# A change to a kernel

A Trainium2 kernel in raw Bass. Each change is traced through the code before it is run; then its result is given, and at the end why.

## The inputs

From the reference program:

~~~python
D_MODEL = 2048
BATCH = 1
SEQ = 512
DEPTH = 1
DEC_BATCH = 1
DEC_SEQ = 64
PAST_LEN = 512
CHUNK = 64
LEFT_CHUNKS = 8
ATT_WINDOW = LEFT_CHUNKS * CHUNK
BAND = ATT_WINDOW + CHUNK
D_ATT = D_MODEL // 2
D_SSM = D_MODEL - D_ATT
HEAD_DIM = 64
N_ATT_HEADS = D_ATT // HEAD_DIM
REL_CLIP = 2 * CHUNK
SSM_GROUP = 16
N_SSM_GROUPS = D_SSM // SSM_GROUP
SSM_STATE = 64
PEER_HEADS = 8
PEER_TOPK = 16
N_KEYS = 128
N_EXPERTS = N_KEYS * N_KEYS
PEER_DKEY = 256
PEER_DHALF = PEER_DKEY // 2
PEER_BLOCK = 128
DN_ALPHA = (2.0 * DEPTH) ** 0.25
DN_BETA = (8.0 * DEPTH) ** -0.25
LN_EPS = 1e-5
RMS_EPS = 1e-6
kernel_name = 'hybrid_stream_encoder_chunkattn_s5_peer_step'
~~~

The reference program's inputs, by name, type and shape:

~~~text
x_prompt: float32 [1, 512, 2048]
x_sample: float32 [1, 64, 2048]
cache_attn_k: float32 [1, 1, 512, 16, 64]
cache_attn_v: float32 [1, 1, 512, 16, 64]
state_ssm_re: float32 [1, 1, 64, 64]
state_ssm_im: float32 [1, 1, 64, 64]
w_in: float32 [1, 2048, 4096]
rel_bias: float32 [1, 16, 257]
norm_attn_g: float32 [1, 1024]
ssm_a_re: float32 [1, 64, 64]
ssm_a_im: float32 [1, 64, 64]
ssm_log_dt: float32 [1, 64]
ssm_b_re: float32 [1, 64, 64, 16]
ssm_b_im: float32 [1, 64, 64, 16]
ssm_c_re: float32 [1, 64, 16, 64]
ssm_c_im: float32 [1, 64, 16, 64]
ssm_d: float32 [1, 64, 16]
ssm_glu_w: float32 [1, 64, 16, 16]
ssm_glu_b: float32 [1, 64, 16]
norm_ssm_g: float32 [1, 1024]
w_out: float32 [1, 2048, 2048]
ln1_g: float32 [1, 2048]
ln1_b: float32 [1, 2048]
peer_wq: float32 [1, 2048, 2048]
peer_keys: float32 [1, 8, 2, 128, 128]
peer_u: float32 [1, 16384, 2048]
peer_v: float32 [1, 16384, 2048]
ln2_g: float32 [1, 2048]
ln2_b: float32 [1, 2048]
~~~

## The kernel

This version passes the check below. Parts that the changes do not touch are left out, as marked.

~~~python
import math
from contextlib import ExitStack
import numpy as np
import concourse.bass as bass
from concourse import mybir
F32 = mybir.dt.float32
U32 = mybir.dt.uint32
ALU = mybir.AluOpType
ACT = mybir.ActivationFunctionType
AX = mybir.AxisListType
P = 128
D = 2048
KT = D // P
TP, TS = 512, 64
T = TP + TS
CH = 64
H, DH = 16, 64
NPAIR = H // 2
REL = 128
EXT = 6 * P
BW = TP + P
GRP, SG, SN = 64, 16, 64
SL = 8
GP = GRP // 2
NW = SL + 1
PH, TOPK, NKEY = 8, 16, 128
KK = PH * TOPK
NA = TS + P
NB = T - NA
CA, CB = NA // SL, NB // SL
CSMP = TS // SL
TILES = [(TS, P), (0, TS), (NA, P), (NA + P, P), (NA + 2 * P, P)]
STEPS = [KK, KK // 2, KK, KK, KK]
NT = len(TILES)
MIXCOL = [P, 0, NA, NA + P, NA + 2 * P]
NGA = 2
NGU = 3
D0 = TILES[NGU][0]
NSD = T - D0
EB = 128
EC = 16
EAHEAD = 32
NE = 2 * KK
ALPHA = 2.0 ** 0.25
LN_EPS, RMS_EPS = 1e-5, 1e-6
NEG = -1e30
LOWEST = -3.0e38
HIGHEST = 3.0e38
MAGIC = 12582912.0
# ... lines 50 to 52 left out
PI_IN = 3.1415925
W_U, W_Q, W_K, W_V, W_MIX, W_WQ = 0, 8, 16, 24, 32, 48
N_UA, N_VA, N_KA, N_QA = 0, 8, 16, 24
N_UB = [48, 49, 66, 67, 68, 69, 70, 71]
N_MA, N_WA = 32, 50
N_VB, N_KB, N_QB = 72, 80, 88
N_MB, N_WB = 96, 112
NSLAB = 128
DEALT = [0, 0, 5, 8, 10, 13, 16, 18, 21, 24, 26, 29]
NDEALT = len(DEALT)
def slab_weight(n):
    for first, w, count in ((N_UA, W_U, 8), (N_VA, W_V, 8), (N_KA, W_K, 8), (N_QA, W_Q, 8), (N_MA, W_MIX, 16), (N_WA, W_WQ, 16), (N_VB, W_V, 8),
                            (N_KB, W_K, 8), (N_QB, W_Q, 8), (N_MB, W_MIX, 16), (N_WB, W_WQ, 16)):
        if first <= n < first + count:
            return w + n - first
    return W_U + N_UB.index(n)
ROWS = ([("u", 0, s) for s in range(STEPS[0])] + [("u", 1, s) for s in range(STEPS[1])]
# ... lines 70 to 78 left out
NR = len(ROWS)
SLOT_FROM = [0, 0, TOPK, TOPK, STEPS[0] + 6, R_U2 + 16]
def ring():
    held = [None] * len(SLOT_FROM)
    turns = [0] * len(SLOT_FROM)
    out = []
    for i in range(NR):
        free = [j for j in range(len(SLOT_FROM)) if i >= SLOT_FROM[j]]
        j = min(free, key=lambda j: (-1 if held[j] is None else held[j], j))
        turns[j] += 1
        out.append((j, turns[j], held[j]))
        held[j] = i
    return out
PLACE = ring()
PARTS = [(0, 0, KK), (1, 0, KK // 2), (2, 0, KK // 2), (2, KK // 2, KK // 2)]
FIRST, LAST = [p[:2] for p in PARTS], [(t, lo + n) for t, lo, n in PARTS]
NACT = len(PARTS)
UNITS_A = [u for m in range(NPAIR) for u in ((m, 0, -1), (m, 0, 0), (m, 1, 0))]
UNITS_B = [(m, hh, j) for m in range(NPAIR) for j in (1, 2, 3) for hh in range(2)]
UNITS = UNITS_A + UNITS_B
NUA, NUB = len(UNITS_A), len(UNITS_B)
PER = {0: 3, 1: 6}
class Chain:
    def __init__(self, eng, sem):
        self.eng, self.sem, self.n = eng, sem, 0
    def __call__(self, ins):
        ins.then_inc(self.sem, 1)
        self.n += 1
        self.eng.wait_ge(self.sem, self.n)
    def zero(self):
        if self.n:
            self.eng.sem_clear(self.sem)
        self.n = 0
def build(nc, a, o):
    ctx = ExitStack()
    with ctx:
        sem = lambda name: ctx.enter_context(nc.semaphore(name))
        arena = ctx.enter_context(nc.sbuf_tensor("arena", [P, 53120], F32))
        low = ctx.enter_context(nc.psum_tensor("low", [P, 2048], F32))
        acc = ctx.enter_context(nc.psum_tensor("acc", [P, 2048], F32))
        L = [low[:, 512 * j:512 * j + 512] for j in range(4)]
        def at(off, n, parts=P):
            return arena[0:parts, off:off + n]
        CONST, GWO, FO, WO, KO, VO, VSO, XO = 0, 768, 1792, 6656, 10752, 15360, 18432, 19456
        H1, H2, H3, H4, H5, H6, H7, H8 = 25600, 28672, 31744, 34880, 35904, 38080, 42176, 44224
# ... lines 124 to 131 left out
        GW = at(GWO, 1024).rearrange("p (m n) -> p m n", m=8)
# ... lines 133 to 135 left out
        kT = at(KO, 8 * T).rearrange("p (m t) -> p m t", m=8)
        vA = at(VO, 8 * NA).rearrange("p (m t) -> p m t", m=8)
        vB = at(VO, 8 * NB).rearrange("p (m t) -> p m t", m=8)
        qA = at(46848, 8 * NA).rearrange("p (m t) -> p m t", m=8)
# ... lines 140 to 157 left out
        GT = [at(FO + 2208 + 256 * j, 256) for j in range(4)]
        KE = [at(FO + 3232 + 256 * j, 256, SG) for j in range(2)]
# ... lines 160 to 165 left out
        relb = at(KO, 257, H)
        ext = at(KO + 320, EXT, H)
        zer = at(KO + 1100, 896)
        tm = [at(49408 + 512 * i, 512).rearrange("p (g h) -> p g h", g=GP) for i in range(4)]
        VsP = at(VSO, 8 * P)
        VsS = at(48384, 8 * P)
        cK = [at(VO + 1536 + 512 * j, 512) for j in range(2)]
        cV = [at(50944 + 512 * j, 512).rearrange("p (k n) -> p k n", k=4) for j in range(2)]
        MbA = [at(H3 + 256 * j, 256).rearrange("p (h c) -> p h c", h=2) for j in range(2)]
        MbS = [at(H3 + 512 + T * j, T) for j in range(2)]
        dgA = [at(H3 + 2560 + 128 * j, 128) for j in range(2)]
        StA = [at(H6 + 576 * j, 576) for j in range(2)]
        PTA = [at(H2 + 1024 + 640 * j, 640) for j in range(2)]
        qS = at(FO + 3744, 8 * P).rearrange("p (m t) -> p m t", m=8)
        MbB = [at(XO + 1280 * j, 1280).rearrange("p (h c) -> p h c", h=2) for j in range(2)]
        dgB = [at(XO + 2560 + 128 * j, 128) for j in range(2)]
        StB = [at(XO + 2816 + 512 * j, 512) for j in range(2)]
        PTB = [at(XO + 3840 + 512 * j, 512) for j in range(2)]
        VsB = [at(XO + 4864 + 384 * j, 384) for j in range(2)]
        st = [at(XO + 5632 + 4 * j, 4) for j in range(2)]
        stA = [at(H3 + 2816 + 4 * j, 4) for j in range(2)]
        yA = at(49408, 8 * NA)
        tokA = at(50944, 8 * NA).rearrange("p (m t) -> p m t", m=8)
        gtA = at(H7, 8 * NA)
        sqA = at(39872, 8 * NA)
        rsA = [at(41408 + NA * j, NA) for j in range(2)]
        yB = at(H2, 8 * NB)
# ... lines 193 to 232 left out
        uscrA = nc.dram_tensor("u_scratch_a", [1024, SL, CA], F32).ap()
        uscrB = nc.dram_tensor("u_scratch_b", [1024, SL, CB], F32).ap()
        yscrA = nc.dram_tensor("y_scratch_a", [1024, SL, CA], F32).ap()
        yscrB = nc.dram_tensor("y_scratch_b", [1024, SL, CB], F32).ap()
        kext = nc.dram_tensor("kernel_scratch", [GRP, SG, 15 * SG], F32).ap()
        tscr = nc.dram_tensor("toeplitz_scratch", [GP, P, 2, P], F32).ap()
        cscr = nc.dram_tensor("c_scratch", [GP, P, 2, P], F32).ap()
        gscr = nc.dram_tensor("g_scratch", [GP, P, 2 * P], F32).ap()
        escr = nc.dram_tensor("distance_scratch", [H, EXT], F32).ap()
        mscr = nc.dram_tensor("bias_scratch", [H, P, BW], F32).ap()
        x1scr = nc.dram_tensor("x1_scratch", [NT, P, D], F32).ap()
        vscr = nc.dram_tensor("v_scratch", [2, P, D], F32).ap()
        ascr = nc.dram_tensor("expert_scratch", [EB * P * NSD, 1], F32).ap()
# ... lines 246 to 260 left out
        t_made = [sem(f"t_made{j}") for j in range(2)]
        h_ready = sem("h_ready")
        y_in = [sem(f"y_in{j}") for j in range(8)]
        y_done, y_out, y_stored, y_moved = (
            [sem(f"{n}_{g}") for g in "ab"] for n in ("y_done", "y_out", "y_stored", "y_moved"))
        kv_out, outs = sem("kv_out"), sem("outputs_stored")
        a_in = [sem(f"a_in{j}") for j in range(2)]
        vt_done, vt_out = sem("vt_done"), sem("vt_out")
        sc_done, mn_ready, ex_done, p_ready, pt_done, pt_out, o_done, o_out = (
            sem(n) for n in ("sc_done", "mn_ready", "ex_done", "p_ready", "pt_done", "pt_out", "o_done", "o_out"))
        gw_ready, yd_ready, gelu_done, gate_done, sig_done, gated = (
            sem(n) for n in ("gw_ready", "yd_ready", "gelu_done", "gate_done", "sig_done", "ssm_gated"))
        sq_ready, sq_used, rt_done, rs_used, cat_ready = (
# ... lines 274 to 294 left out
        block = ctx.enter_context(nc.Block())
        def toeplitz(eng, hf):
            pairs = slice(GP // 2 * hf, GP // 2 * hf + GP // 2)
            for b in range(2):
                eng.wait_ge(ke_stored[b], 16 * 8 * (hf + 1))
            for k in range(SL):
                for g2 in range(2):
                    eng.dma_start(tscr.rearrange("a (k h) g n -> g k h a n", k=SL)[g2, k][:, pairs, :],
                                   kext.rearrange("(a g) h n -> g h a n", g=2)[g2, :, pairs, k * SG:k * SG + P]
                                   ).then_inc(t_made[hf], 16)
        @block.sync
        def _(sp):
            def weights(first, count):
                for n in range(first, first + count):
                    if n >= 2:
                        sp.wait_ge(slab_done, n - 1)
                    sp.dma_start(wring[n % 2].rearrange("p k c -> p (k c)"), a["w"][slab_weight(n)]
                                 ).then_inc(w_in[n % 2], 16)
            def ca_store(g):
                sp.wait_ge(ca_built, g + 1)
                sp.dma_start(cscr[g], CAz[g % 4][:, :, SG:NW * SG]).then_inc(ca_stored[g % 4], 16)
            def gt_store(g):
                sp.wait_ge(gt_ready, g + 1)
                sp.dma_start(gscr[g], GT[g % 4]).then_inc(gt_stored[g % 4], 16)
            def y_tables(group, g):
                if g >= 8:
                    sp.wait_ge(y_done[group], g - 7)
                sp.wait_ge(t_made[g // 16], 16 * 16)
                sp.dma_start(Tt[g % 8].rearrange("p g n -> p (g n)"), tscr[g].rearrange("p g n -> p (g n)")
                             ).then_inc(y_in[g % 8], 16)
                sp.dma_start(CAy[g % 8], cscr[g]).then_inc(y_in[g % 8], 16)
            def pair_in(group, m):
                b = m % 2
                if m >= 2:
                    sp.wait_ge(o_done, (0, NUA)[group] + PER[group] * (m - 1))
                if group == 0:
                    sp.dma_start(cK[b], a["ck"][m]).then_inc(a_in[b], 16)
                    sp.dma_start(cV[b].rearrange("p k n -> p (k n)"), a["cv"][m]).then_inc(a_in[b], 16)
                    for hh in range(2):
                        sp.dma_start(MbS[b][64 * hh:64 * hh + 64], mscr[2 * m + hh, 0:TS, 0:T]).then_inc(a_in[b], 16)
                    sp.dma_start(MbA[b], mscr[2 * m:2 * m + 2].rearrange("h p c -> p h c")[:, :, TP:BW]
                                 ).then_inc(a_in[b], 16)
                else:
                    sp.dma_start(MbB[b], mscr[2 * m:2 * m + 2].rearrange("h p c -> p h c")).then_inc(a_in[b], 16)
            def tokens(t, xin):
                t0, n = TILES[t]
                for r0 in range(0, P, n):
                    sp.dma_start(xin[r0:r0 + n], a["x_tok"][t0:t0 + n, :]).then_inc(xt_in, 16)
# ... lines 343 to 367 left out
            weights(N_QA + 1, 1)
            sp.wait_ge(mscr_made, 16)
            for i in range(6):
                for g in range(8 + 4 * i, 12 + 4 * i):
                    y_tables(0, g)
                weights(N_QA + 2 + i, 1)
                if i < 2:
                    pair_in(0, i)
            sp.wait_ge(y_out[0], 2)
            for t in range(SL):
                sp.dma_start(yscrA.rearrange("(g h) s c -> s h g c", h=SG)[t],
                             U8A[t * SG:(t + 1) * SG]).then_inc(y_stored[0], 16)
            sp.wait_ge(slab_out, N_VA + 8)
            sp.dma_start(o["v_t"].rearrange("(m p) t -> p m t", p=P)[:, :, 0:NA], vA).then_inc(kv_out, 16)
            for m in range(2, NPAIR):
                pair_in(0, m)
            weights(N_MA, 2)
            sp.wait_ge(cat_ready, 2)
            sp.wait_ge(kv_out, 16)
            sp.dma_start(lngA, a["ln1_g"].partition_broadcast(P)).then_inc(ln_in, 16)
            sp.dma_start(lnbA, a["ln1_b"].partition_broadcast(P)).then_inc(ln_in, 16)
# ... lines 389 to 400 left out
            def g_table(g):
                if g >= 8:
                    sp.wait_ge(s_done, GP + g - 7)
                sp.dma_start(GTb[g % 8], gscr[g]).then_inc(g_in[g % 8], 16)
# ... lines 405 to 425 left out
            sp.wait_ge(slab_out, N_QB)
            sp.dma_start(o["k_t"].rearrange("(m p) t -> p m t", p=P), kT).then_inc(kv_out, 16)
            sp.dma_start(o["v_t"].rearrange("(m p) t -> p m t", p=P)[:, :, NA:T], vB).then_inc(kv_out, 16)
            sp.wait_ge(slab_done, N_QB + 8)
# ... lines 430 to 444 left out
            def experts_in(j):
                if j >= 4:
                    sp.wait_ge(ud_used, j - 3)
                sp.dma_start(ud[j % 4].rearrange("p k e -> p (k e)"), a["ut"][j]).then_inc(ud_in[j % 4], 16)
            def products_out(j):
                sp.wait_ge(a_out, j + 1)
                sp.dma_start(ascr.rearrange("(j p t) o -> j p (t o)", p=P, t=NSD)[j], astg[j % 4]
                             ).then_inc(a_st[j % 4], 16)
            def early_sums():
                sp.wait_ge(idx_ready, PH + NT - 1)
                sp.wait_ge(v_stored, 32)
                sp.dma_start(x1f[0], x1scr[0]).then_inc(early_in, 16)
                sp.dma_start(vsum[0], vscr[0]).then_inc(early_in, 16)
                sp.dma_start(x1f[1][0:TS], x1scr[1, 0:TS, :]).then_inc(early_in, 16)
                sp.dma_start(vsum[1][0:TS], vscr[1, 0:TS, :]).then_inc(early_in, 16)
                sp.dma_start(vsum[2][0:TS], vscr[1, TS:P, :]).then_inc(early_in, 16)
            for j in range(EB):
                experts_in(j)
# ... lines 463 to 530 left out
            def e_products(e):
                q = e // EC
                if e % EC == 0 and q >= 4:
                    pool.wait_ge(act_ready, NACT + q - 3)
                pool.indirect_dma_start(
                    out=dots[:, 3 * KK + e:3 * KK + e + 1], out_offset=None, in_=ascr,
                    in_offset=bass.IndirectOffsetOnAxis(ap=idxe[:, e:e + 1], axis=0)).then_inc(e_got[q % 4], 16)
            def sum_store(k):
                pool.wait_ge(staged, k + 1)
                pool.dma_start(vscr[k], vstage).then_inc(v_stored, 16)
# ... lines 541 to 557 left out
        def _(act):
# ... lines 559 to 574 left out
            nc.scalar.activation(cosv, tb, ACT.Sin).then_inc(trig, 1)
            def out_of(n, dst, src, scale=None):
                act.wait_ge(slab_done, n + 1)
                if scale is None:
                    nc.scalar.copy(dst, src).then_inc(slab_out, 1)
                else:
                    nc.scalar.activation(dst, src, ACT.Copy, scale=scale).then_inc(slab_out, 1)
            def u_out(n, m, dst, width):
                out_of(n, dst[:, m], L[n % 2][:, 0:width].rearrange("p (c s) -> p s c", s=SL))
            def u_store(group, uP, uscr, count, lo, hi_, part):
                act.wait_ge(slab_out, count)
                act.dma_start(uscr.rearrange("(m p) s c -> p m (s c)", p=P)[:, lo:hi_],
                              uP[:, lo:hi_].rearrange("p m s c -> p m (s c)")).then_inc(u_stored[group][part], 16)
            def u_move(group, uscr, U8, lo, hi_, part):
                act.wait_ge(u_stored[group][part], 16)
                for k in range(SL):
                    act.dma_start(U8[k * SG:(k + 1) * SG, 8 * lo:8 * hi_],
                                  uscr.rearrange("(g h) s c -> s h g c", h=SG)[SL - 1 - k][:, 8 * lo:8 * hi_]
                                  ).then_inc(u_moved[group], 16)
            for m in range(4):
                u_out(N_UA + m, m, uPA, NA)
# ... lines 596 to 602 left out
            def g_out(g):
                act.wait_ge(gtr, g + 1)
                if g >= 4:
                    act.wait_ge(s_done, g - 3)
                    act.wait_ge(gt_stored[g % 4], 16 * (g // 4))
                nc.scalar.copy(GT[g % 4], gtp[g % 2]).then_inc(gt_ready, 1)
            def state_out(g):
                act.wait_ge(s_done, g + 1)
                nc.scalar.copy(HsA[:, :, g, 1:CA + 1],
                               L[2 + g % 2][:, 0:2 * CA].rearrange("p (r c) -> p r c", r=2)
                               ).then_inc(s_out, 1)
# ... lines 614 to 637 left out
            nc.scalar.copy(VsP, acc[:, 0:1024])
            nc.scalar.copy(VsS[0:TS], acc[0:TS, 1024:2048]).then_inc(vt_out, 1)
            for i in range(5, 8):
                k_last(i)
            def q_out(i):
                n = N_QA + i
                act.wait_ge(slab_done, n + 1)
                for hh in range(2):
                    h64 = slice(64 * hh, 64 * hh + 64)
                    nc.scalar.activation(qS[h64, i, h64], L[n % 2][h64, 0:TS], ACT.Copy, scale=DH ** -0.5)
                nc.scalar.activation(qA[:, i], L[n % 2][:, 0:NA], ACT.Copy, scale=DH ** -0.5).then_inc(slab_out, 1)
            act.wait_ge(zero_done, 2)
            for b in range(2):
# ... lines 651 to 656 left out
                                             "p (g c) -> p g c", c=CA))
                ins.then_inc(y_out[0], 1)
                q_out(4 * b + 3)
            def exp(u):
                b = u < NUA
                rows, keys = shape(u)
                S, stat = (StB, StA)[b][u % 2], (st, stA)[b][u % 2]
                act.wait_ge(mn_ready, u + 1)
                nc.scalar.activation(S[0:rows, 0:keys], S[0:rows, 0:keys], ACT.Exp, bias=stat[0:rows, 0:1],
                                     scale=-1.0, accum_out=stat[0:rows, 1:2]).then_inc(ex_done, 1)
            def shape(u):
                j = UNITS[u][2]
                return (P, T) if j < 0 else (P, P * (j + 1))
            def p_out(u):
                rows, keys = shape(u)
                PT = (PTB, PTA)[u < NUA][u % 2]
                act.wait_ge(pt_done, u + 1)
                if u >= 2:
                    act.wait_ge(o_done, u - 1)
                if keys == T:
                    nc.scalar.copy(PT[:, 0:TP], L[2])
                    nc.scalar.copy(PT[0:TS, TP:TP + P], L[1][0:TS, 0:P]).then_inc(pt_out, 1)
                else:
                    nc.scalar.copy(PT[:, 0:keys], L[2][:, 0:keys]).then_inc(pt_out, 1)
            def o_copy(group, m):
                act.wait_ge(o_done, (0, NUA)[group] + PER[group] * (m + 1))
                if group == 0:
                    src = L[(3, 0)[m % 2]]
                    for hh in range(2):
                        h64 = slice(64 * hh, 64 * hh + 64)
                        nc.scalar.copy(qA[h64, m, 0:TS], src[h64, h64])
                    nc.scalar.copy(qA[:, m, TS:NA], src[:, P:2 * P]).then_inc(o_out, 1)
                else:
                    nc.scalar.copy(qB[:, m, :], L[3][:, 0:NB]).then_inc(o_out, 1)
            exp(0)
            for u in range(NUA):
                if u + 1 < NUA:
                    exp(u + 1)
                p_out(u)
                if u % 3 == 0 and u:
                    o_copy(0, u // 3 - 1)
            o_copy(0, NPAIR - 1)
            act.wait_ge(consts_in, 16 * 8)
            act.wait_ge(o_out, NPAIR)
            nc.scalar.activation(sqA, qA.rearrange("p m t -> p (m t)"), ACT.Square).then_inc(sq_ready, 1)
            act.wait_ge(yd_ready, 1)
            nc.scalar.activation(yA, yA, ACT.Gelu).then_inc(gelu_done, 1)
# ... lines 704 to 714 left out
            def slabs_out(first, count, dst, width):
                for i in range(count):
                    out_of(first + i, dst[:, i, :], L[(first + i) % 2][:, 0:width])
            def ln1_stats(t):
                act.wait_ge(var_ready, t + 1)
                nc.scalar.activation(lnr[:, 0:1], bna[:, 1:2], ACT.Sqrt, bias=eps_ln).then_inc(sd_ready, 1)
            def ln1_out(t):
                t0, n = TILES[t]
                ab, base, banks = (catA, 0, L[2:4]) if t < NGA else (catB, NA, L[0:2])
                for c in range(4):
                    act.wait_ge(x1t_done, 4 * t + c + 1)
                    nc.scalar.copy(half(ab, c)[:, :, t0 - base:t0 - base + n],
                                   banks[c % 2].rearrange("p (q t) -> p q t", q=4)[:, :, 0:n]).then_inc(x1t_out, 1)
                act.dma_start(x1scr[t], x1s[t]).then_inc(x1_stored, 16)
            def scores(t):
                src = acc if t < NGA else low
                if t == NGA:
                    act.wait_ge(x1_stored, 16 * NT)
                for c in range(4):
                    act.wait_ge(score_done, 4 * t + (4 if t == 1 else c + 1))
                    ins = nc.scalar.copy(scored[t][:, 512 * c:512 * c + 512], src[:, 512 * c:512 * c + 512])
                ins.then_inc(score_out, 1)
            def gates(t):
                act.wait_ge(gx, t + 1)
                nc.scalar.activation(rowg[t], rowg[t], ACT.Exp).then_inc(ge, 1)
            def activated(k):
                t, lo, n = PARTS[k]
                act.wait_ge(dots_ready, k + 1)
                if k:
                    act.wait_ge(wts_ready, min(k, NGU))
                nc.scalar.activation(gl[:, lo:lo + n], dots[:, t * KK + lo:t * KK + lo + n], ACT.Gelu
                                     ).then_inc(act_ready, 1)
            def chunk(q):
                act.wait_ge(e_got[q % 4], 16 * EC * (q // 4 + 1))
                act.wait_ge(wts_ready, max(NACT, NACT + q - 7))
                nc.scalar.activation(gl[:, EC * (q % 8):EC * (q % 8) + EC],
                                     dots[:, 3 * KK + EC * q:3 * KK + EC * q + EC], ACT.Gelu).then_inc(act_ready, 1)
            def products(lo, hi_):
                for j in range(lo, hi_):
                    act.wait_ge(ud_used, j + 1)
                    if j >= 4:
                        act.wait_ge(a_st[j % 4], 16 * (j // 4))
                    nc.scalar.copy(astg[j % 4], L[j % 4][:, 0:NSD]).then_inc(a_out, 1)
            def ln2(k, t):
                n = TILES[t][1]
                act.wait_ge(var2, k + 1)
                nc.scalar.activation(lnr[0:n, 0:1], bna[0:n, 1:2], ACT.Sqrt, bias=eps_ln[0:n]).then_inc(sd2, 1)
            def mixed_a(first):
                for i in range(16):
                    act.wait_ge(slab_done, first + i + 1)
                    src = L[(first + i) % 2]
                    nc.scalar.copy(mixA[:, i, 0:TS], src[:, 0:TS])
                    nc.scalar.copy(mixA[:, i, TS:TS + NA], src[:, 0:NA]).then_inc(slab_out, 1)
            def even_out(t):
                act.wait_ge(used, R_V3 + KK * (t - NGU) + KK - 1)
                nc.scalar.copy(x1f[t], acc[:, :]).then_inc(halved, 1)
            mixed_a(N_MA)
            ln1_stats(0)
# ... lines 773 to 780 left out
            act.wait_ge(score_out, 2)
            nc.scalar.copy(acc[:, :], x1s[0]).then_inc(placed, 1)
            act.wait_ge(x1_ready, 2)
            for q in range(2, 8):
# ... lines 785 to 838 left out
            def v_out(m):
                act.wait_ge(vt_done, m + 2)
                if m >= 2:
                    act.wait_ge(o_done, NUA + 6 * (m - 1))
                nc.scalar.copy(VsB[m % 2], L[2][:, 0:NB]).then_inc(vt_out, 1)
            v_out(0)
# ... lines 845 to 858 left out
            o_copy(1, NPAIR - 1)
            act.wait_ge(o_out, 2 * NPAIR)
            for m in range(8):
                act.wait_ge(sq_used, 10 + max(m - 1, 0))
# ... lines 863 to 909 left out
        def _(dve):
# ... lines 911 to 957 left out
            def times(dr, di, ar, ai, br, bi):
                link(tt(ta, ar, br, ALU.mult))
                link(tt(tb, ai, bi, ALU.mult))
                link(tt(dr, ta, tb, ALU.subtract))
                link(tt(ta, ar, bi, ALU.mult))
                link(tt(tb, ai, br, ALU.mult))
                link(tt(di, ta, tb, ALU.add))
# ... lines 965 to 972 left out
            def g_build(g):
                wv = lambda t: t[:, g, 0:SL].unsqueeze(1).unsqueeze(3).to_broadcast([P, 2, SL, SG])
                bv = lambda t: t[:, :, g, :].unsqueeze(2).to_broadcast([P, 2, SL, SG])
                if g >= 2:
                    dve.wait_ge(k_done, g - 1)
                tt(tD[0], wv(Wr), bv(BrBi), ALU.mult)
                link(tt(tD[1], wv(Wi), bv(NBiBr), ALU.mult))
                link(tt(Gb[g % 2], tD[0], tD[1], ALU.add))
                dve.sem_inc(g_built, 1)
                link.zero()
# ... lines 983 to 1005 left out
            def carried(Hs, b):
                full = [P, 2, GP, 8]
                sP, sQ = (scan[q].rearrange("p (r g k) -> p r g k", r=2, g=GP) for q in range(2))
                e = Hs[:, :, :, 8 * b:8 * b + 1].to_broadcast(full)
                dst = Hs[:, :, :, 8 * b + 1:8 * b + 9]
                link(tt(sP, e, Mp[:, 0].unsqueeze(1).to_broadcast(full), ALU.mult))
                link(tt(sQ, e, Mp[:, 1].unsqueeze(1).to_broadcast(full), ALU.mult))
                link(tt(dst, dst, sP, ALU.add))
                link(tt(dst[:, 0], dst[:, 0], sQ[:, 1], ALU.subtract))
                link(tt(dst[:, 1], dst[:, 1], sQ[:, 0], ALU.add))
# ... lines 1016 to 1031 left out
                         glw[:, m, :].unsqueeze(1).to_broadcast([P, 8, SG]),
                         blk.rearrange("p (g k) -> p g k", g=8), ALU.mult)
            ins.then_inc(gw_ready, 1)
            def front(u):
                m, hh, j = UNITS[u]
                A = u < NUA
                b = m % 2
                Mb = (MbB, MbA)[A][b]
                S, stat = (StB, StA)[A][u % 2], (st, stA)[A][u % 2]
                if u in (0, NUA) or UNITS[u - 1][0] != m:
                    dve.wait_ge(a_in[b], 80 * (m // 2 + 1) if A else 80 * 4 + 16 * (m // 2 + 1))
                    link(nc.vector.memset(Mb[0:CH, :, P - CH:P] if A else Mb[0:CH, :, BW - CH:BW], NEG))
                dve.wait_ge(sc_done, u + 1)
                if u >= 2:
                    dve.wait_ge(pt_done, u - 1)
                if j < 0:
                    rows, keys, bias = P, T, MbS[b]
                elif j == 0:
                    rows, keys, bias = P, P, Mb[:, hh, :]
                else:
                    rows, keys, bias = P, P * (j + 1), Mb[:, hh, TP - P * j:BW]
                src = acc[0:rows, 1024 * (u % 2):1024 * (u % 2) + keys] if A else L[u % 2][:, 0:keys]
                nc.vector.tensor_tensor_reduce(S[0:rows, 0:keys], src, bias, -1.0, HIGHEST, ALU.add, ALU.min,
                                               accum_out=stat[0:rows, 0:1]).then_inc(mn_ready, 1)
            def back(u):
                A = u < NUA
                rows = P
                stat, dg = (st, stA)[A][u % 2], (dgB, dgA)[A][u % 2]
                dve.wait_ge(ex_done, u + 1)
                link(nc.vector.reciprocal(stat[0:rows, 2:3], stat[0:rows, 1:2]))
                ts_(dg[0:rows, 0:rows], ident[0:rows, 0:rows], stat[0:rows, 2:3], None, ALU.mult).then_inc(p_ready, 1)
            front(0)
            for u in range(NUA):
                if u + 1 < NUA:
                    front(u + 1)
                back(u)
                if u == 16:
                    dve.wait_ge(y_moved[0], 16)
                    for m in range(8):
                        ym = yA[:, NA * m:NA * m + NA]
                        ins = stt(ym, uPA[:, m].rearrange("p s c -> p (s c)"), dvec[:, m:m + 1], ym, ALU.mult, ALU.add)
# ... lines 1073 to 1087 left out
            ins.then_inc(cat_ready, 1)
            def ln1(t, xin, xhat, lng, lnb, src, between):
                n = TILES[t][1]
                dve.wait_ge(xt_in, 16 * (1, 3, 6, 6, 6)[t])
                dve.wait_ge(ln_in, 32 if t < NGA else 64)
                dve.wait_ge(mt_done, t + 1)
                stt(xhat, xin, ALPHA, src[:, :], ALU.mult, ALU.add).then_inc(res_ready, 1)
                dve.wait_ge(res_ready, t + 1)
                if t == 0:
# ... lines 1097 to 1110 left out
            def top16(v, ix, x, x2):
                link(nc.vector.max(v[:, 0:8], x))
                link(nc.vector.max_index(ix[:, 0:8], v[:, 0:8], x))
                link(nc.vector.match_replace(x2, v[:, 0:8], x, LOWEST))
                link(nc.vector.max(v[:, 8:16], x2))
                link(nc.vector.max_index(ix[:, 8:16], v[:, 8:16], x2))
            def head(t, h):
                for c in range(2):
                    top16(hv[:, 16 * c:16 * c + 16], hi[:, 16 * c:16 * c + 16],
                          scored[t][:, 256 * h + P * c:256 * h + P * c + P], sh2[:, P * c:P * c + P])
                link(nc.vector.tensor_copy(i12[:, :, h, :], hi.rearrange("p (c k) -> p c k", c=2)))
                cd = cand.rearrange("p (a b) -> p a b", a=TOPK)
                link(tt(cd, hv[:, 0:16].unsqueeze(2).to_broadcast([P, TOPK, TOPK]),
                        hv[:, 16:32].unsqueeze(1).to_broadcast([P, TOPK, TOPK]), ALU.add))
                top16(topv[:, h, :], topp[:, 16 * h:16 * h + 16], cand, cand2)
                link.zero()
# ... lines 1127 to 1155 left out
            def logits(t):
                tt(rowg[t].rearrange("p (h k) -> p h k", h=PH), topv, topv[:, :, 0:1].to_broadcast([P, PH, TOPK]),
                   ALU.subtract).then_inc(gx, 1)
                dve.wait_ge(gx, t + 1)
# ... lines 1160 to 1176 left out
            def gate(t):
                rv = rowg[t].rearrange("p (h k) -> p h k", h=PH)
                dve.wait_ge(ge, t + 1)
                link(nc.vector.reduce_sum(hs8, rv, AX.X))
                link(nc.vector.reciprocal(hs8, hs8))
                link(tt(wts[:, t * KK:(t + 1) * KK].rearrange("p (h k) -> p h k", h=PH), rv,
                        hs8.unsqueeze(2).to_broadcast([P, PH, TOPK]), ALU.mult))
                if STEPS[t] < KK:
                    link(nc.vector.tensor_copy(wts[TS:P, t * KK:t * KK + STEPS[t]],
                                               wts[TS:P, t * KK + STEPS[t]:(t + 1) * KK]))
                link.zero()
            def weighted(k):
                t, lo, n = PARTS[k]
                dve.wait_ge(act_ready, k + 1)
                wv_ = wts[:, t * KK + lo:t * KK + lo + n]
                link(tt(wv_, wv_, gl[:, lo:lo + n], ALU.mult))
                dve.sem_inc(wts_ready, 1)
            def weighted_chunk(q):
                dve.wait_ge(act_ready, NACT + q + 1)
                wv_ = wts[:, 3 * KK + EC * q:3 * KK + EC * q + EC]
                link(tt(wv_, wv_, gl[:, EC * (q % 8):EC * (q % 8) + EC], ALU.mult))
                dve.sem_inc(wts_ready, 1)
            def place(t, src):
                link(nc.vector.tensor_copy(acc[:, :], src))
                dve.sem_inc(placed, 1)
# ... lines 1202 to 1250 left out
            def rows(n=1):
                for _ in range(n):
                    at_row[0] += 1
                    one_row(next(order))
            def rows_to(i):
                rows(i - at_row[0])
# ... lines 1257 to 1388 left out
        def _(pe):
            mm = nc.tensor.matmul
            def slab(n, rhs, width, between=None):
                pe.wait_ge(w_in[n % 2], 16 * (n // 2 + 1))
                if n >= 2:
                    pe.wait_ge(slab_out, n - 1)
                for k in range(KT):
                    ins = mm(L[n % 2][:, 0:width], wring[n % 2][:, k, :], rhs(k), start=k == 0, stop=k == KT - 1)
                    if k == KT - 1:
                        ins.then_inc(slab_done, 1)
                    elif between:
                        between(k)
# ... lines 1401 to 1405 left out
            def g_turn(g):
                pe.wait_ge(g_built, g + 1)
                if g >= 2:
                    pe.wait_ge(gt_ready, g - 1)
                for r in range(2):
                    ins = nc.tensor.transpose(gtp[g % 2][:, P * r:P * r + P],
                                              Gb[g % 2][:, r].rearrange("p k h -> p (k h)"), ident)
                ins.then_inc(gtr, 1)
            hf = lambda g2: slice(64 * g2, 64 * g2 + 64)
            def state_in(g):
                pe.wait_ge(gt_ready, g + 1)
                pe.wait_ge(u_moved[0], 16 * SL * 2)
                if g >= 2:
                    pe.wait_ge(s_out, g - 1)
                for r in range(2):
                    for g2 in range(2):
                        ins = mm(L[2 + g % 2][hf(g2), CA * r:CA * r + CA], GT[g % 4][:, P * r + 64 * g2:P * r + 64 * g2 + 64],
                                 U8A[:, 2 * g + g2, :], start=True, stop=True)
                ins.then_inc(s_done, 1)
# ... lines 1425 to 1455 left out
            pe.wait_ge(h_ready, 1)
            def y_pair(group, g, dst, U8, Hs, width):
                pe.wait_ge(y_in[g % 8], 32 * (g // 8 + 1 + 4 * group))
                for g2 in range(2):
                    d = dst[g2]
                    mm(d, Tt[g % 8][:, g2, :], U8[:, 2 * g + g2, :], start=True, stop=False)
                    for r in range(2):
                        ins = mm(d, CAy[g % 8][hf(g2), r, :], Hs[hf(g2), r, g, 0:width], start=False, stop=r == 1)
                ins.then_inc(y_done[group], 1)
            def y_first(g):
                c0 = 512 * (g // 16) + CA * (g % 16)
                y_pair(0, g, [acc[:, 1024 * g2 + c0:1024 * g2 + c0 + CA] for g2 in range(2)], U8A, HsA, CA)
            def four(first):
                def between(k):
                    if k % 4 == 0:
                        y_first(first + k // 4)
                return between
            for i in range(8):
                slab(N_QA + i, xa, NA, four(4 * i))
            pe.wait_ge(y_out[0], 2)
            def score(u):
                m, hh, j = UNITS[u]
                A = u < NUA
                b = m % 2
                if u in (0, NUA) or UNITS[u - 1][0] != m:
                    pe.wait_ge(a_in[b], 80 * (m // 2 + 1) if A else 80 * 4 + 16 * (m // 2 + 1))
                if u >= 2:
                    pe.wait_ge(mn_ready, u - 1)
                if j < 0:
                    sc = acc[:, 1024 * (u % 2):1024 * (u % 2) + T]
                    mm(sc[:, 0:TP], qS[:, m, :], cK[b], start=True, stop=True)
                    ins = mm(sc[:, TP:T], qS[:, m, :], kT[:, m, 0:TS], start=True, stop=True)
                elif j == 0:
                    ins = mm(acc[:, 1024 * (u % 2):1024 * (u % 2) + P], qA[hf(hh), m, TS:NA], kT[hf(hh), m, TS:NA],
                             start=True, stop=True)
                else:
                    n = P * (j + 1)
                    ins = mm(L[u % 2][:, 0:n], qB[hf(hh), m, P * (j - 1):P * j], kT[hf(hh), m, TS:TS + n],
                             start=True, stop=True)
                ins.then_inc(sc_done, 1)
            def turn(u):
                j = UNITS[u][2]
                S, dg = ((StB, StA)[u < NUA][u % 2], (dgB, dgA)[u < NUA][u % 2])
                pe.wait_ge(p_ready, u + 1)
                if u:
                    pe.wait_ge(pt_out, u)
                if j < 0:
                    for k in range(4):
                        mm(L[2][:, P * k:P * k + P], S[:, P * k:P * k + P], dg, start=True, stop=True)
                    ins = mm(L[1][0:TS, 0:P], S[:, TP:T], dg, start=True, stop=True)
                else:
                    for k in range(j + 1):
                        ins = mm(L[2][:, P * k:P * k + P], S[:, P * k:P * k + P], dg, start=True, stop=True)
                ins.then_inc(pt_done, 1)
            def values(u):
                m, hh, j = UNITS[u]
                A = u < NUA
                b = m % 2
                PT = (PTB, PTA)[A][u % 2]
                pe.wait_ge(pt_out, u + 1)
                if u in (0, NUA) or UNITS[u - 1][0] != m:
                    pair = m if A else NPAIR + m
                    if A and m >= 2:
                        pe.wait_ge(o_out, m - 1)
                    if not A:
                        pe.wait_ge(o_out, pair)
                        pe.wait_ge(vt_out, m + 2)
                own = P * m + 64 * hh
                if j < 0:
                    d = L[(3, 0)[m % 2]][:, 0:P]
                    for k in range(4):
                        mm(d, cV[b][:, k, :], PT[:, P * k:P * k + P], start=k == 0, stop=False)
                    ins = mm(d, VsS[0:TS, own:own + P], PT[0:TS, TP:TP + P], start=False, stop=True)
                else:
                    d = L[(3, 0)[m % 2]][hf(hh), P:2 * P] if A else L[3][hf(hh), P * (j - 1):P * j]
                    for k in range(j + 1):
                        vs = VsP[:, own:own + 64] if k == 0 else VsB[b][:, P * (k - 1) + 64 * hh:P * (k - 1) + 64 * hh + 64]
                        ins = mm(d, vs, PT[:, P * k:P * k + P], start=k == 0, stop=k == j)
                ins.then_inc(o_done, 1)
            pe.wait_ge(slab_out, N_QA + 8)
            score(0)
            score(1)
            for u in range(NUA):
                if u + 2 < NUA:
                    score(u + 2)
                turn(u)
                if u:
                    values(u - 1)
            values(NUA - 1)
            pe.wait_ge(gw_ready, 1)
            pe.wait_ge(pt_out, NUA)
            pe.wait_ge(mn_ready, NUA)
            pe.wait_ge(o_out, NPAIR)
            pe.wait_ge(sq_ready, 1)
            for m in range(8):
# ... lines 1551 to 1561 left out
            def residual(t, mix, base, dst):
                c0 = MIXCOL[t] - base
                for f in range(KT):
                    ins = nc.tensor.transpose(dst[:, P * f:P * f + P], mix[:, f, c0:c0 + P], ident)
                ins.then_inc(mt_done, 1)
            def turned(t, banks):
                pe.wait_ge(x1_ready, t + 1)
                for c in range(4):
                    if 4 * t + c >= 2:
                        pe.wait_ge(x1t_out, 4 * t + c - 1)
                    for q in range(4):
                        f = 4 * c + q
                        ins = nc.tensor.transpose(banks[c % 2][:, P * q:P * q + P], x1s[t][:, P * f:P * f + P], ident)
                    ins.then_inc(x1t_done, 1)
            def scores(t, qp, base, keys, dst):
                c0 = MIXCOL[t] - base
                if t:
                    pe.wait_ge(score_out, t)
                for c in range(4):
                    for q in range(4):
                        ins = mm(dst[:, 512 * c + P * q:512 * c + P * q + P], qp[:, 4 * c + q, c0:c0 + P],
                                 keys[:, P * (4 * c + q):P * (4 * c + q) + P], start=True, stop=True)
                    ins.then_inc(score_done, 1)
# ... lines 1585 to 1610 left out
            def s_pair(g):
                b = g // 4
                if g % 4 == 0 and b >= 2:
                    pe.wait_ge(s_out, GP + b - 1)
                pe.wait_ge(g_in[g % 8], 16 * (g // 8 + 1))
                for r in range(2):
                    for g2 in range(2):
                        c0 = 2 * CB * (g % 4) + CB * r
                        ins = mm(L[2 + b % 2][hf(g2), c0:c0 + CB],
                                 GTb[g % 8][:, P * r + 64 * g2:P * r + 64 * g2 + 64], U8B[:, 2 * g + g2, :],
                                 start=True, stop=True)
                ins.then_inc(s_done, 1)
            def y_second(g):
                if g % 8 == 0 and g:
                    pe.wait_ge(y_out[1], g // 8)
                c0 = 1024 + CB * (g % 8)
                y_pair(1, g, [low[:, c0 + 512 * g2:c0 + 512 * g2 + CB] for g2 in range(2)], U8B, HsB, CB)
            def eight(pair, first):
                def between(k):
                    if k % 2 == 0:
                        pair(first + k // 2)
                return between
# ... lines 1633 to 1650 left out
            def squares(first):
                for m in range(8):
                    pe.wait_ge(sq_ready, first + m + 1)
                    mm(L[2][:, 0:NB], ones, sqB[m % 2], start=m == 0, stop=m == 7).then_inc(sq_used, 1)
            squares(2)
            pe.wait_ge(rt_done, 3)
            pe.wait_ge(slab_out, N_QB + 8)
            def v_turn(m):
                if m:
                    pe.wait_ge(pt_out, NUA + 6 * m)
                for k in range(3):
                    ins = nc.tensor.transpose(L[2][:, P * k:P * k + P], vB[:, m, P * k:P * k + P], ident)
                ins.then_inc(vt_done, 1)
# ... lines 1664 to 1708 left out
_INS = ["x_a", "x_b", "x_tok", "w", "a_re", "a_im", "log_dt", "h0_re", "h0_im", "b_re", "b_im", "c_re", "c_im",
        "rel_bias", "ident", "block", "iota", "ssm_d", "glu_b", "g_attn", "g_ssm", "glu_w", "ck", "cv",
        "ln1_g", "ln1_b", "ln2_g", "ln2_b", "keys_t", "peer_u", "peer_v", "ut", "tok_off"]
_OUTS = {"y": (T, D), "k_t": (1024, T), "v_t": (1024, T), "h": (P, 128)}
# ... lines 1713 to 1743 left out
def kernel(**inputs):
# ... lines 1745 to 1749 left out
    for name in _INS:
        x = np.ascontiguousarray(laid[name])
        arrays[f"in_{name}"] = x
        a[name] = nc.dram_tensor(f"in_{name}", x.shape, mybir.dt.from_np(x.dtype), kind="ExternalInput").ap()
    for name, shape in _OUTS.items():
        o[name] = nc.dram_tensor(f"out_{name}", shape, F32, kind="ExternalOutput").ap()
# ... lines 1756 to 1765 left out
~~~

## The check

Each version is built for the chip and then run in the instruction-level simulator with its race detector on. The run must end, and the outputs must be finite and agree with the reference within bounds. A version can fail by a data race, a semaphore race, a deadlock, NaN or inf, wrong values, a read of memory that it has not written, or a refusal by the build. The simulator fills memory that was never written with NaN and refuses most reads of bytes that still belong to an earlier tile.

## Change 1, to the kernel above

~~~diff
--- before.py
+++ after.py
@@ -98,6 +98,8 @@
 UNITS = UNITS_A + UNITS_B
 NUA, NUB = len(UNITS_A), len(UNITS_B)
 PER = {0: 3, 1: 6}
+def lane_of(u):
+    return u % 3 if u < NUA else u % 2
 class Chain:
     def __init__(self, eng, sem):
         self.eng, self.sem, self.n = eng, sem, 0
@@ -173,8 +175,8 @@
         cV = [at(50944 + 512 * j, 512).rearrange("p (k n) -> p k n", k=4) for j in range(2)]
         MbA = [at(H3 + 256 * j, 256).rearrange("p (h c) -> p h c", h=2) for j in range(2)]
         MbS = [at(H3 + 512 + T * j, T) for j in range(2)]
-        dgA = [at(H3 + 2560 + 128 * j, 128) for j in range(2)]
-        StA = [at(H6 + 576 * j, 576) for j in range(2)]
+        dgA = [at(H3 + 2560 + 128 * j, 128) for j in range(3)]
+        StA = [at(H6 + 576 * j, 576) for j in range(3)]
         PTA = [at(H2 + 1024 + 640 * j, 640) for j in range(2)]
         qS = at(FO + 3744, 8 * P).rearrange("p (m t) -> p m t", m=8)
         MbB = [at(XO + 1280 * j, 1280).rearrange("p (h c) -> p h c", h=2) for j in range(2)]
@@ -183,7 +185,8 @@
         PTB = [at(XO + 3840 + 512 * j, 512) for j in range(2)]
         VsB = [at(XO + 4864 + 384 * j, 384) for j in range(2)]
         st = [at(XO + 5632 + 4 * j, 4) for j in range(2)]
-        stA = [at(H3 + 2816 + 4 * j, 4) for j in range(2)]
+        SCA = [0, 1024, 1536]
+        stA = [at(H3 + 2944 + 4 * j, 4) for j in range(3)]
         yA = at(49408, 8 * NA)
         tokA = at(50944, 8 * NA).rearrange("p (m t) -> p m t", m=8)
         gtA = at(H7, 8 * NA)
@@ -660,7 +663,7 @@
             def exp(u):
                 b = u < NUA
                 rows, keys = shape(u)
-                S, stat = (StB, StA)[b][u % 2], (st, stA)[b][u % 2]
+                S, stat = (StB, StA)[b][lane_of(u)], (st, stA)[b][lane_of(u)]
                 act.wait_ge(mn_ready, u + 1)
                 nc.scalar.activation(S[0:rows, 0:keys], S[0:rows, 0:keys], ACT.Exp, bias=stat[0:rows, 0:1],
                                      scale=-1.0, accum_out=stat[0:rows, 1:2]).then_inc(ex_done, 1)
@@ -689,9 +692,10 @@
                 else:
                     nc.scalar.copy(qB[:, m, :], L[3][:, 0:NB]).then_inc(o_out, 1)
             exp(0)
+            exp(1)
             for u in range(NUA):
-                if u + 1 < NUA:
-                    exp(u + 1)
+                if u + 2 < NUA:
+                    exp(u + 2)
                 p_out(u)
                 if u % 3 == 0 and u:
                     o_copy(0, u // 3 - 1)
@@ -1037,12 +1041,14 @@
                 A = u < NUA
                 b = m % 2
                 Mb = (MbB, MbA)[A][b]
-                S, stat = (StB, StA)[A][u % 2], (st, stA)[A][u % 2]
+                S, stat = (StB, StA)[A][lane_of(u)], (st, stA)[A][lane_of(u)]
                 if u in (0, NUA) or UNITS[u - 1][0] != m:
                     dve.wait_ge(a_in[b], 80 * (m // 2 + 1) if A else 80 * 4 + 16 * (m // 2 + 1))
                     link(nc.vector.memset(Mb[0:CH, :, P - CH:P] if A else Mb[0:CH, :, BW - CH:BW], NEG))
                 dve.wait_ge(sc_done, u + 1)
-                if u >= 2:
+                if A and u >= 3:
+                    dve.wait_ge(pt_done, u - 2)
+                elif not A:
                     dve.wait_ge(pt_done, u - 1)
                 if j < 0:
                     rows, keys, bias = P, T, MbS[b]
@@ -1050,20 +1056,21 @@
                     rows, keys, bias = P, P, Mb[:, hh, :]
                 else:
                     rows, keys, bias = P, P * (j + 1), Mb[:, hh, TP - P * j:BW]
-                src = acc[0:rows, 1024 * (u % 2):1024 * (u % 2) + keys] if A else L[u % 2][:, 0:keys]
+                src = acc[0:rows, SCA[u % 3]:SCA[u % 3] + keys] if A else L[u % 2][:, 0:keys]
                 nc.vector.tensor_tensor_reduce(S[0:rows, 0:keys], src, bias, -1.0, HIGHEST, ALU.add, ALU.min,
                                                accum_out=stat[0:rows, 0:1]).then_inc(mn_ready, 1)
             def back(u):
                 A = u < NUA
                 rows = P
-                stat, dg = (st, stA)[A][u % 2], (dgB, dgA)[A][u % 2]
+                stat, dg = (st, stA)[A][lane_of(u)], (dgB, dgA)[A][lane_of(u)]
                 dve.wait_ge(ex_done, u + 1)
                 link(nc.vector.reciprocal(stat[0:rows, 2:3], stat[0:rows, 1:2]))
                 ts_(dg[0:rows, 0:rows], ident[0:rows, 0:rows], stat[0:rows, 2:3], None, ALU.mult).then_inc(p_ready, 1)
             front(0)
+            front(1)
             for u in range(NUA):
-                if u + 1 < NUA:
-                    front(u + 1)
+                if u + 2 < NUA:
+                    front(u + 2)
                 back(u)
                 if u == 16:
                     dve.wait_ge(y_moved[0], 16)
@@ -1479,14 +1486,16 @@
                 b = m % 2
                 if u in (0, NUA) or UNITS[u - 1][0] != m:
                     pe.wait_ge(a_in[b], 80 * (m // 2 + 1) if A else 80 * 4 + 16 * (m // 2 + 1))
-                if u >= 2:
+                if A and u >= 3:
+                    pe.wait_ge(mn_ready, u - 2)
+                elif not A:
                     pe.wait_ge(mn_ready, u - 1)
                 if j < 0:
-                    sc = acc[:, 1024 * (u % 2):1024 * (u % 2) + T]
+                    sc = acc[:, 0:T]
                     mm(sc[:, 0:TP], qS[:, m, :], cK[b], start=True, stop=True)
                     ins = mm(sc[:, TP:T], qS[:, m, :], kT[:, m, 0:TS], start=True, stop=True)
                 elif j == 0:
-                    ins = mm(acc[:, 1024 * (u % 2):1024 * (u % 2) + P], qA[hf(hh), m, TS:NA], kT[hf(hh), m, TS:NA],
+                    ins = mm(acc[:, SCA[u % 3]:SCA[u % 3] + P], qA[hf(hh), m, TS:NA], kT[hf(hh), m, TS:NA],
                              start=True, stop=True)
                 else:
                     n = P * (j + 1)
@@ -1495,7 +1504,7 @@
                 ins.then_inc(sc_done, 1)
             def turn(u):
                 j = UNITS[u][2]
-                S, dg = ((StB, StA)[u < NUA][u % 2], (dgB, dgA)[u < NUA][u % 2])
+                S, dg = ((StB, StA)[u < NUA][lane_of(u)], (dgB, dgA)[u < NUA][lane_of(u)])
                 pe.wait_ge(p_ready, u + 1)
                 if u:
                     pe.wait_ge(pt_out, u)
@@ -1533,11 +1542,11 @@
                         ins = mm(d, vs, PT[:, P * k:P * k + P], start=k == 0, stop=k == j)
                 ins.then_inc(o_done, 1)
             pe.wait_ge(slab_out, N_QA + 8)
-            score(0)
-            score(1)
+            for u in range(3):
+                score(u)
             for u in range(NUA):
-                if u + 2 < NUA:
-                    score(u + 2)
+                if u + 3 < NUA:
+                    score(u + 3)
                 turn(u)
                 if u:
                     values(u - 1)
~~~

### Trace

1. Hunks in the diff's order.
 - `lane_of(u)`: new helper, u % 3 for A units, u % 2 for B units.
 - `dgA`, `StA`: from 2 to 3 buffers at H3+2560 and H6.
 - `SCA = [0, 1024, 1536]`; `stA` moves to H3+2944, 3 buffers.
 - `exp`: S and stat by lane; the ACT loop now issues `exp(u + 2)` ahead of `p_out(u)`.
 - `front`: lanes; the A wait becomes `pt_done` >= u - 2 from u = 3; source is `acc` at SCA.
 - `back`: lanes for stat and dg; the DVE loop runs `front` two ahead.
 - `score`: the A wait becomes `mn_ready` >= u - 2 from u = 3; j < 0 writes `acc[:, 0:T]`, j == 0 writes SCA.
 - `turn`: S and dg by lane.
 - PE loop: three scores first, then `score(u + 3)` ahead of `turn(u)` and `values(u - 1)`.

2. SBUF extents. `StA` spans 38080 to 38080 + 3·576 = 39808. `sqA` starts at 39872, so the printed neighbour is clear by 64 words. `dgA` spans H3+2560 to H3+2944, and `stA` spans H3+2944 to H3+2956, below H4 = H3+3136. `MbS` ends at H3+512+1152 = H3+1664. No two of these printed buffers meet. The `at(...)` lines are partly left out, so an unprinted name over 39232..39808 cannot be judged.

3. Do the lanes match the unit kinds? UNITS_A lists three units per m: (m,0,-1), (m,0,0), (m,1,0), with NPAIR = 8 and NUA = 24. So u % 3 == 0 is always j < 0 and takes acc columns 0..575, banks 0 and 1. u % 3 == 1 takes 1024..1151 in bank 2, and u % 3 == 2 takes 1536..1663 in bank 3. No two lanes share a bank, and each `front` reads exactly what its `score` wrote: `SCA[0] = 0` equals the start of `acc[:, 0:T]`. Closed by the SCA values.

4. Is a score bank rewritten before it is read? `score(3)` rewrites banks 0 and 1 after `pe.wait_ge(mn_ready, u - 2)`, value 1, which only `front(0)`'s reduce supplies, on completion. `score(4)` waits for 2, and `score(23)` waits for 21, meaning `front(20)`. DVE raises `mn_ready` in unit order. For the first unit of each lane, `pe.wait_ge(y_out[0], 2)` and `pe.wait_ge(slab_out, N_QA + 8)` stand before `score(0)`. Closed by those waits.

5. Are S, stat and dg reused too early? `front(3)` writes `StA[0]` after `pt_done` >= 1, which `turn(0)`'s last matmul raises. That matmul is in program order behind the others, and the Trainium skill's TensorE page says matmuls start and complete in program order. `turn(0)` read both S and dg of lane 0, so `back(3)`'s write of `dgA[0]` is behind it too. `stat[:, 0:1]` was read by `exp(0)`, which precedes `back(0)` through `ex_done`, hence `p_ready`, hence `turn(0)`. For u = 23, `pt_done` >= 21 means `turn(20)`, the same lane 2. Closed by `dve.wait_ge(pt_done, u - 2)`.

6. Does the B group change? `lane_of` returns u % 2 for u >= 24, and the `elif not A` waits stay `pt_done` u - 1 and `mn_ready` u - 1. At u = 24 these are 23 and 23, as before. `exp`, `back` and `turn` index StB, st and dgB by 0 or 1. Nothing moves.

7. Do the first trips advance?
 - PE issues score 0, 1, 2, all m = 0, with `a_in[0]` >= 80 asked once. SP's `pair_in(0, 0)` makes 5 DMAs of 16 (cK, cV, two MbS, one MbA), 80 in all.
 - PE u = 0: `score(3)` (m = 1) asks `a_in[1]` >= 80, given by `pair_in(0, 1)`, issued without an `o_done` wait. Then `turn(0)`.
 - DVE runs front 0, 1, 2, back 0; ACT runs exp 0, 1, 2, `p_out(0)`.
 - PE u = 1: `score(4)`, `turn(1)`, `values(0)`, giving `o_done` = 1. `turn(1)` needs `p_ready` 2, from `back(1)` after `front(3)`, whose wait `pt_done` 1 is met.
 - PE u = 2: `score(5)`, `turn(2)`, `values(1)`, giving `o_done` = 2.

 These trips run.

8. What happens at PE u = 3? The first call is `score(6)`, UNITS[6] = (2, 0, -1), so m = 2 and b = 0. UNITS[5][0] is 1, so the pair wait applies: `pe.wait_ge(a_in[b], 80 * (m // 2 + 1) ...)`, which is `a_in[0]` >= 160. Only 80 has been delivered, by pair 0.

 The other 80 must come from `pair_in(0, 2)`. It begins with `if m >= 2: sp.wait_ge(o_done, (0, NUA)[group] + PER[group] * (m - 1))`, which is `o_done` >= 0 + 3·1 = 3.

 `o_done` is raised once per `values`. The third increment is `values(2)`. The loop issues `values(u - 1)` at u = 3, after `score(6)` and `turn(3)`. So PE waits for a load that waits for a PE instruction behind the wait.

9. Could anything break this circle? `values(2)` stands behind `pe.wait_ge` in the PE stream. The skill's page allows only LDWEIGHTS to be pulled ahead, while matmuls stay in program order; a blocked wait is not passed by a later matmul's increment. The printed increment of `o_done` is only `ins.then_inc(o_done, 1)` in `values`, and `a_in` is raised only in `pair_in`. The B threshold of 80·4 + 16·(m // 2 + 1) agrees that each buffer gets exactly four A loads of 80, with no surplus for pair 2 to borrow.

10. How did the earlier order stand? There `score(u + 2)` reached unit 6 at u = 4, after `values(2)` had been issued at u = 3, so `o_done` 3 was reachable. One further score of lead moves it ahead of the call that frees cK, cV and the bias buffers of parity 0. `a_in`, cK and cV still have two buffers, while the score lead is now a whole pair.

11. The other engines at that point. DVE can reach `front(5)` and `back(3)`, then `front(6)` asks `a_in[0]` >= 160 and stops. ACT can reach `exp(5)`, then `p_out(3)` waits for `pt_done` 4, which is `turn(3)`, behind `score(6)`. SP holds at `pair_in(0, 2)`. No engine on this path can release another.

12. Is anything met sooner? The PSUM targets of the early turns, L[2] and L[1], are outside `acc`. `p_out` still guards PTA with `o_done` u - 1: at u = 2 that is 1, met by `values(0)`. The new `StA[2]`, `dgA[2]` and `stA` places are written by DVE or ACT before their readers, ordered by `mn_ready`, `ex_done` and `p_ready`. The only earlier risk left is an unprinted occupant of the third buffers, for which no printed line speaks.

13. Weighing: the buffer rotation, bank split and reuse waits close. The circle `score(6)` → `a_in[0]` 160 → `pair_in(0, 2)` → `o_done` 3 → `values(2)` → behind `score(6)` is fixed by program order and does not depend on timing. The forecast is that the run stops at unit 6 with PE, SP, DVE and ACT waiting on each other.

Verdict before the run: it deadlocks (chance of passing: 2 in 100).

### Result

The version deadlocked.

~~~text
DeadlockException: Deadlock detected!
simulate(): machine quiescent with 6 timeline(s) still parked — deadlock:
  Core 0: SP waits for PE, PE waits for SP.
  Core 0: SP is stuck at I-412 (DMACopy, kernel.py:334): o_done (Sem184) is 2 and must be >= 3. PE I-15158 (Matmult, kernel.py:1542) would add 1, but comes 9 instructions after I-15147, where PE is stuck; 69 more instructions would add to it.
  Core 0: PE is stuck at I-15147 (EventSemaphore, just before kernel.py:1495): a_in0 (Sem174) is 80 and must be >= 160. SP I-412 (DMACopy, kernel.py:334) would add 16, but SP is stuck at it; 18 more instructions would add to it.
  Core 0: DVE is stuck at I-8672 (Memset, kernel.py:1047): a_in0 (Sem174) is 80 and must be >= 160. SP I-412 (DMACopy, kernel.py:334) would add 16, but SP is stuck at it; 18 more instructions would add to it.
  Core 0: ACT is stuck at I-6600 (EventSemaphore, just before kernel.py:680): pt_done (Sem182) is 3 and must be >= 4. PE I-15156 (Matmult, kernel.py:1514) would add 1, but comes 8 instructions after I-15147, where PE is stuck; 68 more instructions would add to it.
  Core 0: PL is stuck at I-1707 (EventSemaphore, just before kernel.py:530): idx_ready (Sem213) is 0 and must be >= 1. DVE I-8948 (EventSemaphore, just before kernel.py:112) would add 1, but comes 179 instructions after I-8672, where DVE is stuck; 11 more instructions would add to it.
~~~

## Trying a fix

Step 8 found this circle: PE's `a_in0` 80 of 160 is `score(6)`, SP's `o_done` 2 of 3 is `pair_in(0, 2)`, and the missing increment is `values(2)`. The repair must issue `values(u - 1)` before `score(u + 3)`; two-deep pair buffers can stay.

~~~diff
--- before.py
+++ after.py
@@ -1546,9 +1546,9 @@
                 score(u)
             for u in range(NUA):
-                if u + 3 < NUA:
-                    score(u + 3)
                 turn(u)
                 if u:
                     values(u - 1)
+                if u + 3 < NUA:
+                    score(u + 3)
             values(NUA - 1)
             pe.wait_ge(gw_ready, 1)
~~~

At u = 3, `values(2)` brings `o_done` to 3 before `score(6)` asks for 160; later pairs repeat this. `front(u + 2)` needs only `score(u + 2)`, issued a trip earlier, so `back(u)` and `turn(u)` still advance. Reuse waits keep their counts. The remaining risk is an unprinted occupant of the third `StA`, `dgA` or moved `stA` buffers, which the deadlock may have hidden. That risk is moderate. Chance of passing: 77 in 100.

The patched version passed the check.

The pass confirms that the new order cures the circle and leaves no other failure in this check; the patched version was not run on a chip.

PE's order is again that of the passing kernel, so the deeper score lead is given up; the third lanes and the longer DVE and ACT leads stay.

"must issue" is too strong: a third input slot is another place. "needs only `score(u + 2)`" omits `pt_done` and `a_in`.

## Why change 1 failed

The deciding rule is that a queue stopped at a wait does not run its own later increment; it comes from the code's program order and the message. What protected these lines before was the call order: `values(2)` was issued a trip before `score(6)`.

A chip would hang too: the circle does not depend on timing, and the Trainium skill's page on debugging hangs lists unsatisfiable semaphore waits as a cause (not run).

The trace in hindsight. The forecast of the trace was right, and steps 8 and 9 decided it. Step 11's account of DVE, ACT and SP agrees with the message. Steps 2 and 12 left open whether an unprinted name occupies the third `StA`; the patched version keeps those `StA`, `dgA` and `stA` places, so its pass settles that for the check.

To carry over. When a software pipeline's lead grows, find the first unit that needs a reused input slot and check that neither the instruction freeing the slot nor one that it depends on stands behind the wait on the waiting engine; here the score, statistic and diagonal buffers (`StA`, `stA`, `dgA`) were rotated deeper while the pair inputs kept two slots.
